# A change to a kernel

A Trainium2 kernel in Tile. Each change is traced through the code before it is run; then its result is given, and at the end why.

## The inputs

From the reference program:

~~~python
D_MODEL = 1024
BATCH = 1
SEQ = 1024
DEPTH = 1
DEC_BATCH = 8
DEC_SEQ = 16
PAST_LEN = 256
CHUNK = 64
D_SSM = 512
SSM_GROUP = 16
N_SSM_GROUPS = D_SSM // SSM_GROUP
SSM_STATE = 64
D_POOL = 256
POOL_WINDOWS = (2, 4, 8, 16)
N_POOL_GROUPS = len(POOL_WINDOWS)
POOL_GROUP = D_POOL // N_POOL_GROUPS
POOL_BUF = max(POOL_WINDOWS) - 1
N_MEM = 256
MEM_HEADS = 4
D_MEM = 256
MEM_HEAD_DIM = D_MEM // MEM_HEADS
D_MIX = D_SSM + D_POOL + D_MEM
N_BRANCH = 3
D_FF = 2816
CONV_W = 3
EPS = 1e-6
DT_MIN = 1e-3
DT_MAX = 1e-1
kernel_name = "hybrid_streaming_encoder_step"
F32 = jnp.float32
~~~

The reference program's inputs, by name, type and shape:

~~~text
x_prompt: float32 [1, 1024, 1024]
x_sample: float32 [8, 16, 1024]
mem_prompt: float32 [1, 256, 1024]
cache_mem_k: float32 [1, 8, 256, 4, 64]
cache_mem_v: float32 [1, 8, 256, 4, 64]
state_ssm_re: float32 [1, 8, 32, 64]
state_ssm_im: float32 [1, 8, 32, 64]
state_pool: float32 [1, 8, 15, 256]
state_conv: float32 [1, 8, 2, 2816]
g_pre1: float32 [1, 1024]
w_in: float32 [1, 1024, 1024]
ssm_lam_re: float32 [1, 32, 64]
ssm_lam_im: float32 [1, 32, 64]
ssm_log_dt: float32 [1, 32]
ssm_b_re: float32 [1, 32, 64, 16]
ssm_b_im: float32 [1, 32, 64, 16]
ssm_c_re: float32 [1, 32, 16, 64]
ssm_c_im: float32 [1, 32, 16, 64]
ssm_d: float32 [1, 512]
w_glu: float32 [1, 512, 512]
b_glu: float32 [1, 512]
w_pool: float32 [1, 4, 64, 64]
pool_scale: float32 [1, 256]
g_mem: float32 [1, 1024]
w_mem_k: float32 [1, 1024, 256]
w_mem_v: float32 [1, 1024, 256]
w_gate: float32 [1, 1024, 3072]
b_gate: float32 [1, 3072]
w_br_ssm: float32 [1, 512, 1024]
w_br_pool: float32 [1, 256, 1024]
w_br_mem: float32 [1, 256, 1024]
w_out: float32 [1, 1024, 1024]
g_post1: float32 [1, 1024]
g_pre2: float32 [1, 1024]
w_ffn_up: float32 [1, 1024, 5632]
w_dw: float32 [1, 3, 2816]
b_dw: float32 [1, 2816]
w_ffn_down: float32 [1, 2816, 1024]
g_post2: float32 [1, 1024]
~~~

## The kernel

This version passes the check below. Parts that the changes do not touch are left out, as marked.

~~~python
from contextlib import ExitStack
import concourse.bass as bass
import concourse.tile as tile
from concourse import mybir
from concourse.masks import make_identity
F32 = mybir.dt.float32
F32R = mybir.dt.float32r
I32 = mybir.dt.int32
AF = mybir.ActivationFunctionType
OP = mybir.AluOpType
AX = mybir.AxisListType
PSUM = bass.MemoryType.PSUM
DRAM = bass.MemoryType.DRAM
NT = 1152
NFF = 22
EPS = 1e-6
NSG = 6
V_GPRE1, V_GPRE2, V_GMEM, V_BGATE, V_BGLU = 0, 8, 16, 24, 48
V_PSCALE, V_D, V_WDW, V_BDW, V_GPOST1, V_GPOST2, V_N = 52, 54, 58, 124, 146, 154, 162
C_INV, C_INVW, C_E16, C_N = 0, 32, 34, 50
LOG2E = 1.4426950408889634
LN2_HI, LN2_LO = 0.693145751953125, 1.42860682030941723212e-6
INV2PI = 0.15915494309189535
PI2_1, PI2_2, PI2_3 = 6.28125, 1.93500518798828125e-3, 3.0199159819567e-7
RMAGIC = 12582912.0
class K:
    def __init__(self, tc, ctx, I, O, dbg=None):
        self.tc, self.nc, self.ctx, self.I, self.O = tc, tc.nc, ctx, I, O
        self.dbg = dbg or {}
        self.const = ctx.enter_context(tc.tile_pool(name="const", bufs=1))
        self.mp = ctx.enter_context(tc.tile_pool(name="m", bufs=9))
        self.raw = ctx.enter_context(tc.tile_pool(name="raw", bufs=3))
        self.w1 = ctx.enter_context(tc.tile_pool(name="w1", bufs=6))
        self.dram = ctx.enter_context(tc.tile_pool(name="dram", bufs=1, space=DRAM))
        self.ps = ctx.enter_context(tc.tile_pool(name="ps", bufs=4, space=PSUM))
    def pc(self):
        return self.ps.tile([128, 512], F32, tag="c", name="pc")
    def sm(self):
        return self.ps.tile([128, 512], F32, tag="s", name="ps")
    def mtile(self, shape, dt=F32, name="mt"):
        return self.mp.tile(shape, dt, tag="m", name=name)
    def rawtile(self, shape, name="rawt"):
        return self.raw.tile(shape, F32, tag="raw", name=name)
    def dump(self, name, ap):
        if name in self.dbg:
            self.nc.sync.dma_start(self.dbg[name], ap)
    def split(self, hi, lo, src, eng=None):
        nc = self.nc
        nc.scalar.activation(hi, src, AF.Copy)
        (eng or nc.vector).tensor_sub(lo, src, hi)
    def load_raw(self, src, shape=(128, 8, 128)):
        r = self.rawtile(list(shape))
        self.nc.sync.dma_start(r, src)
        return r
    def load_w(self, src, shape=(128, 8, 128), pool=None, tag="w", dst=None, r=None):
        pool = pool or self.w1
        if r is None:
            r = self.load_raw(src, shape)
        if dst is None:
            dst = [pool.tile(list(shape), F32R, tag=tag, name=n) for n in ("whi", "wlo")]
        self.split(dst[0], dst[1], r)
        return dst
    def rsqrt(self, pool, ss, n):
        nc = self.nc
        v = pool.tile([128, n], F32, tag="rs_v", name="rs_v", bufs=2)
        nc.vector.tensor_scalar(v, ss, 1.0 / 1024, EPS, op0=OP.mult, op1=OP.add)
        y = pool.tile([128, n], F32, tag="rs_y", name="rs_y", bufs=2)
        t = pool.tile([128, n], F32, tag="rs_t", name="rs_t", bufs=2)
        ti, yi = t.bitcast(I32), y.bitcast(I32)
        nc.vector.tensor_scalar(ti, v.bitcast(I32), 1, None, op0=OP.logical_shift_right)
        nc.vector.tensor_scalar(yi, ti, -1, 1597463007, op0=OP.mult, op1=OP.add)
        for _ in range(3):
            nc.vector.scalar_tensor_tensor(t, y, -0.5, y, op0=OP.mult, op1=OP.mult)
            nc.vector.tensor_mul(t, t, v)
            nc.vector.scalar_tensor_tensor(y, t, 1.5, y, op0=OP.add, op1=OP.mult)
        return y
    def row_bcast(self, pool, rs, n, bank=None):
        nc = self.nc
        d = pool.tile([128, n, 128], F32, tag="tmp", name="diag")
        nc.vector.tensor_mul(d, self.ident[:, None, :].to_broadcast([128, n, 128]),
                             rs[:, :, None].to_broadcast([128, n, 128]))
        b = (self.sm() if bank is None else bank)[:, 0:n * 128]
        nc.tensor.matmul(b, self.ones, d.rearrange("p t n -> p (t n)"), start=True, stop=True)
        return b
    def mm3(self, out, whi, wlo, xhi, xlo, start, stop):
        nc = self.nc
        nc.tensor.matmul(out, whi, xhi, start=start, stop=False)
        nc.tensor.matmul(out, whi, xlo, start=False, stop=False)
        nc.tensor.matmul(out, wlo, xhi, start=False, stop=stop)
    def consts(self):
        nc, c = self.nc, self.const
        self.vec = c.tile([128, V_N], F32, name="vec")
        nc.scalar.dma_start(self.vec, self.I["vec"])
        self.cst = c.tile([128, C_N], F32, name="cst")
        nc.scalar.dma_start(self.cst, self.I["cst"])
        self.ident = c.tile([128, 128], F32, name="ident")
        make_identity(nc, self.ident)
        self.ones = c.tile([128, 128], F32, name="ones")
        nc.gpsimd.memset(self.ones, 1.0)
    def feat_split(self, x, hi, lo, col, ks):
        nc = self.nc
        for k in ks:
            g = self.vec[:, col + k:col + k + 1]
            nc.scalar.activation(hi[:, k, :], x[:, k, :], AF.Copy, scale=g)
            nc.vector.scalar_tensor_tensor(lo[:, k, :], x[:, k, :], g, hi[:, k, :], op0=OP.mult, op1=OP.subtract)
    def feat_rms(self, P, x, n, engs):
        nc = self.nc
        ss = self.sm()[:, 0:n]
        for a in range(4):
            sq = P.tile([128, 2, n * 128], F32, tag="sq", name="sq")
            xa = x[:, 2 * a:2 * a + 2]
            if engs[a] is nc.scalar:
                nc.scalar.activation(sq, xa, AF.Square)
            else:
                engs[a].tensor_mul(sq, xa, xa)
            for k in range(2):
                for t in range(n):
                    nc.tensor.matmul(ss[:, t:t + 1], sq[:, k, t * 128:t * 128 + 128], self.ones[:, 0:1],
                                     start=(a, k, t) == (0, 0, 0), stop=(a, k, t) == (3, 1, n - 1))
        return self.rsqrt(P, ss, n)
    def h_load(self, c):
        x = self.mtile([128, 8, 384], F32, "xT")
        for a in range(4):
            self.nc.sync.dma_start(x[:, 2 * a:2 * a + 2], self.I["xT"][c][:, 2 * a:2 * a + 2])
        return x
    def h_split(self, x):
        hi = self.mtile([128, 8, 384], F32R, "hhi")
        lo = self.mtile([128, 8, 384], F32R, "hlo")
        self.hhi.append(hi)
        self.hlo.append(lo)
        self.feat_split(x, hi, lo, V_GPRE1, range(8))
    def h_rms(self, P, c, x, engs):
        rs = self.feat_rms(P, x, 3, engs)
        self.nc.scalar.activation(self.rb[:, c, :], self.row_bcast(P, rs, 3), AF.Copy)
    def proj(self, w, c, nk, xhi, xlo, wk=0, bank=None):
        whi, wlo = w
        b = (self.pc() if bank is None else bank)[:, 0:384]
        for kt in range(nk):
            self.mm3(b, whi[:, wk + kt, :], wlo[:, wk + kt, :], xhi(kt, c), xlo(kt, c), kt == 0, kt == nk - 1)
        return b
    def hx(self):
        return (lambda kt, c: self.hhi[c][:, kt, :]), (lambda kt, c: self.hlo[c][:, kt, :])
    @staticmethod
    def ch(c):
        return slice(c * 384, c * 384 + 384)
    def z_tile(self, w, c):
        return self.proj(w, c, 8, *self.hx())
    def scaled(self, P, c, b):
        sg = P.tile([128, 384], F32, tag="sg", name="sg")
        self.nc.vector.tensor_mul(sg, b, self.rb[:, c, :])
        return sg
    @staticmethod
    def pieces(c):
        return (((0, 2, 0, 144, 0), (2, 1, 0, 96, 288)),
                ((2, 1, 96, 144, 0), (3, 2, 0, 144, 48), (5, 1, 0, 48, 336)),
                ((5, 1, 48, 144, 0), (6, 2, 0, 144, 96)))[c]
    def mem_load(self):
        x = self.mtile([128, 8, 256], F32, "mem")
        for a in range(2):
            self.nc.sync.dma_start(x[:, 4 * a:4 * a + 4], self.I["memT"][:, 4 * a:4 * a + 4])
        return x
    def mem_prep(self, P, x):
        nc = self.nc
        mhi = self.mtile([128, 8, 256], F32R, "mhi")
        mlo = self.mtile([128, 8, 256], F32R, "mlo")
        self.feat_split(x, mhi, mlo, V_GMEM, range(8))
        rs = self.feat_rms(P, x, 2, [nc.gpsimd] * 4)
        rsm = P.tile([128, 2], F32, tag="rsm", name="rsm")
        nc.vector.tensor_copy(rsm, rs)
        rbs = P.tile([128, 256], F32, tag="find", name="rbs")
        nc.scalar.activation(rbs, self.row_bcast(P, rsm, 2), AF.Copy)
        return mhi, mlo, rsm, rbs
    def mem_kv(self, P, mem, nm, ws):
        nc = self.nc
        mhi, mlo, rs, rbs = mem
        kvs = P.tile([128, 2, 256], F32, tag="tmp", name="kvs")
        kv = [self.sm()[:, 0:256] for _ in range(2)]
        for h in range(2):
            whi, wlo = ws[h]
            for o in range(2):
                sl = slice(o * 128, o * 128 + 128)
                for k in range(4):
                    kt = 4 * h + k
                    if nm == "mk":
                        self.mm3(kv[o], whi[:, k, sl], wlo[:, k, sl], mhi[:, kt, :], mlo[:, kt, :], kt == 0, kt == 7)
                    else:
                        self.mm3(kv[o], mhi[:, kt, sl], mlo[:, kt, sl], whi[:, k, :], wlo[:, k, :], kt == 0, kt == 7)
        for o in range(2):
            if nm == "mk":
                nc.vector.tensor_mul(kvs[:, o, :], kv[o], rbs)
            else:
                nc.scalar.activation(kvs[:, o, :], kv[o], AF.Copy, scale=rs[:, o:o + 1])
        nc.sync.dma_start(self.O[nm], kvs)
    def start(self, P, pair, done):
        nc = self.nc
        self.hhi, self.hlo = [], []
        sh = (128, 4, 256)
        I = self.I
        V, G = nc.vector, nc.gpsimd
        x0 = self.h_load(0)
        rw = [self.load_raw(I["w_in"][m]) for m in pair]
        xm = self.mem_load()
        w = [self.load_w(None, r=rw[0])]
        self.h_split(x0)
        w.append(self.load_w(None, r=rw[1]))
        self.h_rms(P, 0, x0, (V, G, V, G))
        for i in range(2):
            done(pair[i], 0, self.z_tile(w[i], 0))
        x1 = self.h_load(1)
        wk = [self.load_w(I["w_mk"][h], sh) for h in range(2)]
        mem = self.mem_prep(P, xm)
        self.mem_kv(P, mem, "mk", wk)
        self.h_split(x1)
        self.h_rms(P, 1, x1, [G] * 4)
        for i in range(2):
            done(pair[i], 1, self.z_tile(w[i], 1))
        x2 = self.h_load(2)
        wv = [self.load_w(I["w_mv"][h], sh) for h in range(2)]
        self.mem_kv(P, mem, "mv", wv)
        self.h_split(x2)
        self.h_rms(P, 2, x2, [G] * 4)
        for i in range(2):
            done(pair[i], 2, self.z_tile(w[i], 2))
    def ssm_params(self, P):
        nc = self.nc
        V = nc.vector
        self.pp = pp = P
        par = pp.tile([128, 3, 16], F32, name="par", tag="par")
        nc.scalar.dma_start(par, self.I["lam"])
        lr, li = par[:, 0, :], par[:, 1, :]
        self.sm_n = 0
        def T(shape=(128, 16)):
            self.sm_n += 1
            return pp.tile(list(shape), F32, name=f"pr{self.sm_n}", tag=f"pr{self.sm_n}", bufs=1)
        ni = T()
# ... lines 236 to 248 left out
        dt, mag, x = T(), T(), T()
        V.tensor_copy(x, par[:, 2, :])
        exp(dt, x)
        V.tensor_mul(x, lr, dt)
# ... lines 253 to 256 left out
        V.tensor_scalar(tn, th, INV2PI, RMAGIC, op0=OP.mult, op1=OP.add)
# ... lines 258 to 264 left out
        nc.scalar.activation(sc, sc, AF.Sin)
        sn, cs = sc[:, 0], sc[:, 1]
        self.PW = PW = T((128, 2, 9, 16))
        V.memset(PW[:, 0, 8, :], 1.0)
        V.memset(PW[:, 1, 8, :], 0.0)
        V.tensor_mul(PW[:, 0, 7, :], mag, cs[:, 0, :])
        V.tensor_mul(PW[:, 1, 7, :], mag, sn[:, 0, :])
        t1, t2 = T((128, 4, 16)), T((128, 4, 16))
        def cpow(dst, src, by):
            n = dst[1] - dst[0]
            d, s = slice(9 - dst[1], 9 - dst[0]), slice(9 - src[1], 9 - src[0])
            by = 8 - by
            br = PW[:, 0, by:by + 1, :].to_broadcast([128, n, 16])
            bi = PW[:, 1, by:by + 1, :].to_broadcast([128, n, 16])
            V.tensor_mul(t1[:, :n], PW[:, 0, s], br)
            V.tensor_mul(t2[:, :n], PW[:, 1, s], bi)
            V.tensor_sub(PW[:, 0, d], t1[:, :n], t2[:, :n])
            V.tensor_mul(t1[:, :n], PW[:, 0, s], bi)
            V.tensor_mul(t2[:, :n], PW[:, 1, s], br)
            V.tensor_add(PW[:, 1, d], t1[:, :n], t2[:, :n])
# ... lines 285 to 306 left out
        self.bc = bc = P.tile([128, 4, 16, 16], F32, tag="bc", name="bc")
        nc.sync.dma_start(bc, self.I["bc"])
        tm = P.tile([128, 576], F32, tag="tg", name="tm")[:, :512].rearrange("p (i b c) -> p i b c", i=2, b=16)
        G = nc.gpsimd
        zr = z[:, 0, :, None].to_broadcast([128, 16, 16])
        zi = z[:, 1, :, None].to_broadcast([128, 16, 16])
        G.tensor_mul(tm[:, 0], bc[:, 1], zi)
        G.tensor_mul(tm[:, 1], bc[:, 0], zi)
# ... lines 315 to 318 left out
        self.bb = bc[:, 0:2]
        self.w8 = (cs[:, 1, :], sn[:, 1, :])
        self.h0 = P.tile([128, 2, 16, 8], F32, tag="h0", name="h0")
        nc.sync.dma_start(self.h0, self.I["st"])
        self.fin = P.tile([128, 2, 16], F32, tag="fin", name="fin")
        self.find = P.tile([128, 2, 16, 8], F32, tag="find", name="find")
        self.dump("PW", PW)
        self.dump("bb", self.bb)
        self.ar = [self.mtile([128, 3072], F32, f"ar{i}") for i in range(3)]
    def ssm_table(self, P, q):
        V = self.nc.vector
        bq = slice(4 * q, 4 * q + 4)
        W = self.ar[2][:, 1024 * (q % 2):1024 * (q % 2) + 1024].rearrange("p (i b k) -> p i b k", i=2, b=4)
        for i in range(2):
            V.tensor_copy(W[:, i, :, 0], self.w8[i][:, bq])
        L = 1
        while L < 128:
            br = W[:, 0, :, L - 1:L].to_broadcast([128, 4, L])
            bi = W[:, 1, :, L - 1:L].to_broadcast([128, 4, L])
            a = P.tile([128, 256], F32, tag="tw", name="wa")[:, :4 * L].rearrange("p (b k) -> p b k", b=4)
            b = P.tile([128, 256], F32, tag="tw", name="wb")[:, :4 * L].rearrange("p (b k) -> p b k", b=4)
            s, d = slice(0, L), slice(L, 2 * L)
            V.tensor_mul(a, W[:, 0, :, s], br)
            V.tensor_mul(b, W[:, 1, :, s], bi)
# ... lines 343 to 348 left out
    def ssm_prep(self, P, q):
        nc = self.nc
        G, V = nc.gpsimd, nc.vector
        bq = slice(4 * q, 4 * q + 4)
        PW = self.PW
        def pw(i, t0, n):
            return PW[:, i, t0:t0 + n, bq].rearrange("p t b -> p b t")[:, :, :, None].to_broadcast([128, 4, n, 16])
        def cf(a, n):
            return a[:, bq, None, :].to_broadcast([128, 4, n, 16])
        br, bi = cf(self.bb[:, 0], 8), cf(self.bb[:, 1], 8)
        BA = self.ar[2][:, 2048:3072].rearrange("p (i b t c) -> p i b t c", i=2, b=4, t=8)
        tm = P.tile([128, 576], F32, tag="tg", name="tg")[:, :512].rearrange("p (b t c) -> p b t c", b=4, t=8)
# ... lines 361 to 367 left out
        CA = P.tile([128, 2, 4, 9, 16], F32, tag="CA", name="CA")
        tm = P.tile([128, 576], F32, tag="tg", name="tg").rearrange("p (b t c) -> p b t c", b=4, t=9)
# ... lines 370 to 376 left out
        BAT = ar[:, 0:1024].rearrange("p (b i n) -> p b i n", b=4, i=2)
# ... lines 378 to 400 left out
        gs = P.tile([128, 128], F32, tag="gs", name="gs")
# ... lines 402 to 404 left out
        DG = self.DG[q]
        nc.sync.dma_start(DG[0:8].rearrange("s c (g d) -> (c g) s d", g=8), gs.rearrange("p (s c) -> p s c", s=8))
        Ts = P.tile([128, 8, 128], F32, tag="CA", name="Ts")
# ... lines 408 to 411 left out
    def ssm_main(self, P, q, D, prep):
        nc = self.nc
        G, V = nc.gpsimd, nc.vector
        BAT, Cs, Tq, W = prep
        U = P.tile([128, 8, 144], F32, tag="U", name="U")
# ... lines 417 to 429 left out
        def tmp(n=512, w=4):
            return P.tile([128, 576], F32, tag="tmp", name="tmp")[:, :n].rearrange("p (b k) -> p b k", b=w)
        Vt = P.tile([128, 2, 4, 128], F32, tag="V", name="V")
# ... lines 433 to 440 left out
        R = tmp()
# ... lines 442 to 444 left out
        Y = Vt
# ... lines 446 to 448 left out
        Xs = P.tile([128, 4, 2, 144], F32, tag="Xs", name="Xs")
# ... lines 450 to 462 left out
        sm = P.tile([128, 4, 4, 8], F32, tag="sd", name="sd")
# ... lines 464 to 479 left out
        Yo = P.tile([128, 8, 144], F32, tag="Yo", name="Yo")
# ... lines 481 to 489 left out
        DY = self.dram.tile([8, 16, 8, 144], F32, tag="DY", name="DY", bufs=4)
        nc.sync.dma_start(DY.rearrange("o c g k -> (o c) g k"), Yo)
        return DY
    def ssm_out(self, P):
        nc = self.nc
        nc.scalar.dma_start(self.O["ssm_p"], self.fin)
        nc.scalar.dma_start(self.O["ssm_s"], self.find)
    def pool_load(self, P, pb):
        nc = self.nc
        E = P.tile([128, 8, 162], F32, tag="U", name="E")
        nc.gpsimd.memset(E[:, :, 0:2], 0.0)
        sp = P.tile([128, 8, 8, 2], F32, tag="pst", name="pst")
        nc.sync.dma_start(sp, self.I["pst"][pb])
        D = self.Dz[4 + pb].rearrange("j p k -> p j k")
        nc.sync.dma_start(E[:, :, 2:130], D[:, :, 0:128])
        dz = P.tile([128, 8, 16], F32, tag="pst", name="dz")
# ... lines 506 to 512 left out
    def shift_add(self, out, x, s, rows=slice(0, 128)):
        V = self.nc.vector
        if s < 8:
            V.tensor_add(out[rows, s:8, :], x[rows, s:8, :], x[rows, 0:8 - s, :])
            V.tensor_add(out[rows, 0:s, 1:162], x[rows, 0:s, 1:162], x[rows, 8 - s:8, 0:161])
        else:
            V.tensor_add(out[rows, :, 1:162], x[rows, :, 1:162], x[rows, :, 0:161])
    def pool_branch(self, P, pb, E):
        nc = self.nc
        V, G = nc.vector, nc.gpsimd
        def grow(src, s, rows=slice(0, 128)):
            t = P.tile([128, 8, 162], F32, tag={2: "Xs", 4: "Yo"}.get(s, "U"), name=f"S{s}")
            G.memset(t[rows, :, 0:1], 0.0)
            self.shift_add(t, src, s, rows)
            return t
        diff = P.tile([128, 8, 144], F32, tag="Xs" if pb else "Yo", name="diff")
        def fin(S, rows):
            w = self.cst[rows, C_INVW + pb:C_INVW + pb + 1]
            tab = self.cst[rows, C_INV + 16 * pb:C_INV + 16 * pb + 16].rearrange("p (j k) -> p j k", j=8)
            V.tensor_mul(S[rows, :, 2:4], S[rows, :, 2:4], tab)
            V.tensor_sub(diff[rows, :, 0:2], S[rows, :, 2:4], E[rows, :, 2:4])
            V.scalar_tensor_tensor(diff[rows, :, 2:128], S[rows, :, 4:130], w, E[rows, :, 4:130], op0=OP.mult, op1=OP.subtract)
            for k in range(2):
                V.scalar_tensor_tensor(diff[rows, :, 128 + k:144:2], S[rows, :, 132 + k:162:4], w,
                                       E[rows, :, 132 + k:162:4], op0=OP.mult, op1=OP.subtract)
        lo, hi = slice(0, 64), slice(64, 128)
# ... lines 539 to 552 left out
        wp = P.tile([128, 128], F32, tag="gs", name="wp")
        nc.sync.dma_start(wp, self.I["w_pool"][pb])
        for c in range(3):
            b = self.sm()[:, 0:384]
            nc.tensor.matmul(b, wp, df[:, self.ch(c)], start=True, stop=True)
            yp = P.tile([128, 384], F32, tag="tmp", name="ypool")
            nc.scalar.activation(yp, b, AF.Copy, scale=self.vec[:, V_PSCALE + pb:V_PSCALE + pb + 1])
            nc.sync.dma_start(self.Dpool[pb][:, self.ch(c)], yp)
    def attention_decode(self, P):
        nc = self.nc
        cq = P.tile([128, 768], F32, tag="CA", name="cq")
# ... lines 564 to 574 left out
        for b in range(8):
            if b % 2 == 0:
                ck = P.tile([128, 2, 2, 256], F32, tag="U", name="ck")
# ... lines 578 to 583 left out
        mx = P.tile([128, 4], F32, tag="mxd", name="mx")
# ... lines 585 to 587 left out
        rs = P.tile([128, 4], F32, tag="rsum", name="rsum")
        p = P.tile([128, 4, 256], F32, tag="bc", name="pd")
        for h in range(4):
            nc.scalar.activation(p[:, h, :], sc[h // 2][:, h % 2, :], AF.Exp, bias=mx[:, h:h + 1], scale=0.125,
                                 accum_out=rs[:, h:h + 1])
        nc.vector.reciprocal(rs, rs)
        nc.vector.tensor_mul(p, p, rs[:, :, None].to_broadcast([128, 4, 256]))
        PT = P.tile([128, 4, 2, 128], F32, tag="V", name="PT")
        for a in range(2):
            t = self.sm().rearrange("p (h m l) -> p h m l", h=2, m=2)
            for h in range(2):
                for m in range(2):
                    nc.tensor.transpose(t[:, h, m, :], p[:, 2 * a + h, m * 128:(m + 1) * 128], self.ident)
            nc.vector.tensor_copy(PT[:, 2 * a:2 * a + 2], t)
        yield
        od = self.sm().rearrange("p (b h s) -> p b h s", b=8, h=2)
        for b in range(8):
            if b % 2 == 0:
                cv = P.tile([128, 2, 2, 256], F32, tag="U", name="cv")
                nc.sync.dma_start(cv, self.I["cv"][b // 2])
            for hp in range(2):
                for m in range(2):
                    nc.tensor.matmul(od[:, b, hp, :], cv[:, b % 2, m, hp * 128:hp * 128 + 128],
                                     PT[:, 2 * (b // 4) + hp, m, 32 * (b % 4):32 * (b % 4) + 32], start=m == 0, stop=m == 1)
        ot = P.tile([128, 2, 8, 16], F32, tag="tmp", name="otd")
        for hp in range(2):
            for e in range(2):
                es = slice(64 * e, 64 * e + 64)
                nc.vector.tensor_copy(ot[es, hp].rearrange("p j (b k) -> p b j k", k=2),
                                      od[es, :, hp, 16 * e:16 * e + 16].rearrange("p b (j k) -> p b j k", k=2))
# ... lines 618 to 620 left out
    def attention(self, P, pools):
        nc = self.nc
        a0, a1 = [self.mtile([128, 3072], F32R, f"at{i}") for i in range(2)]
        a2 = self.mtile([128, 3072], F32, "at2")
        Qh = a0[:, 0:2048].rearrange("p (h j k) -> p h j k", h=2, j=8)
        Ql = a1[:, 0:2048].rearrange("p (h j k) -> p h j k", h=2, j=8)
# ... lines 627 to 630 left out
        r = P.tile([128, 2, 256], F32, tag="tmp", name="kr")
        nc.sync.dma_start(r, self.O["mk"])
        self.split(Kh, Kl, r)
        for hp in range(2):
            r = P.tile([128, 8, 128], F32, tag="U", name="qr")
            nc.sync.dma_start(r, self.Dq[hp].rearrange("p (j k) -> p j k", j=8)[:, :, 0:128])
            self.split(Qh[:, hp], Ql[:, hp], r)
        r = P.tile([128, 2, 2, 2, 64], F32, tag="tmp", name="vr")
        nc.sync.dma_start(r.rearrange("p m a e d -> p m (a e d)"), self.O["mv"])
        nc.gpsimd.memset(a2[:, 0:1024], 1.0)
        vh = va.rearrange("p m (a e) d -> p m a e d", e=2)
        for e in range(2):
            nc.gpsimd.tensor_copy(vh[:, :, :, e, 64 * e:64 * e + 64], r[:, :, :, e, :])
        sel = P.tile([4, 4, 128], F32R, tag="tg", name="sel")
        nc.vector.tensor_copy(sel, self.ident[0:4, 0:4, None].to_broadcast([4, 4, 128]))
        mx = P.tile([128, 8, 2, 2], F32, tag="mx", name="mx")
        mT = a1[0:4, 2048:3072].rearrange("p (j k) -> p j k", j=8)
        for j in range(8):
            sc = [self.sm().rearrange("p (h m) -> p h m", h=2) for _ in range(2)]
            for e in range(2):
                es = slice(64 * e, 64 * e + 64)
                for hp in range(2):
                    nc.tensor.matmul(sc[e][:, hp, :], Qh[es, hp, j, :], Kh[es, hp, :], start=True, stop=True)
                nc.vector.tensor_reduce(mx[:, j, e, :], sc[e], axis=AX.X, op=OP.max)
            if j == 3:
                next(dec)
        for g in range(2):
            t = self.sm()
            for j in range(4):
                nc.tensor.transpose(t[0:4, j * 128:j * 128 + 128], mx[:, 4 * g + j].rearrange("p e h -> p (e h)"), self.ident)
            nc.scalar.activation(mT[:, 4 * g:4 * g + 4], t[0:4].rearrange("p (j k) -> p j k", j=4), AF.Copy, scale=-1.0)
        next(dec)
        pools[0]()
        n = 0
        for g in range(2):
            gs = slice(4 * g, 4 * g + 4)
            for hp in range(2):
                yt = P.tile([128, 4, 128], F32, tag="tmp", name="yt")
                yf = yt.rearrange("p j k -> p (j k)")
                for e in range(2):
                    es, zs = slice(64 * e, 64 * e + 64), slice(64 - 64 * e, 128 - 64 * e)
                    pT = a2[:, 1024 + 1024 * (n % 2):2048 + 1024 * (n % 2)].rearrange("p (m l) -> p m l", m=2)
                    n += 1
                    for m in range(2):
                        s = self.sm()
                        ms = slice(128 * m, 128 * m + 128)
                        nc.tensor.matmul(s, Kh[es, hp, ms], Qh[es, hp, gs], start=True, stop=False)
                        nc.tensor.matmul(s, Kh[es, hp, ms], Ql[es, hp, gs], start=False, stop=False)
                        nc.tensor.matmul(s, Kl[es, hp, ms], Qh[es, hp, gs], start=False, stop=False)
                        nc.tensor.matmul(s, sel[:, 2 * e + hp, :], mT[:, gs], start=False, stop=True)
                        nc.scalar.activation(pT[:, m, :], s, AF.Exp, scale=0.125)
                    o = self.sm()
                    for m in range(2):
                        nc.tensor.matmul(o, va[:, m, 2 * hp + e, :], pT[:, m, :], start=m == 0, stop=m == 1)
                    nc.vector.reciprocal(yf[es], o[zs])
                    nc.vector.tensor_mul(yf[es], o[es], yf[es])
# ... lines 687 to 690 left out
    def phase1(self):
        nc, tc = self.nc, self.tc
        D = self.dram
        self.Dmem = D.tile([2, 128, NT], F32, name="Dmem")
        self.Dpool = D.tile([2, 128, NT], F32, name="Dpool")
        self.Dz = [D.tile([8, 128, 144], F32, name=f"Dz{m}") for m in range(6)]
        self.DG = [D.tile([16, 16, 128], F32, name=f"DG{q}") for q in range(4)]
        self.Dq = D.tile([2, 128, NT], F32, name="Dq")
        self.Dsg = D.tile([8 + NSG, 3, 128, 384], F32, name="Dsg")
        self.rbs = ExitStack()
        self.rb = self.rbs.enter_context(tc.tile_pool(name="rb", bufs=1)).tile([128, 3, 384], F32, name="rb")
        with ExitStack() as ctx:
            def pool(name, bufs):
                return ctx.enter_context(tc.tile_pool(name=name, bufs=bufs))
            P = _Multi(pool("p1", 1), {"U": pool("p1u", 2), "tmp": pool("p1m", 2), "sg": pool("p1s", 3),
                                       "tw": pool("p1w", 2), "pst": pool("p1t", 2)})
            P.alias = {"sq": "U"}
            def done(m, c, b):
                sg = self.scaled(P, c, b)
                if m >= 6:
                    nc.sync.dma_start(self.Dq[m - 6][:, self.ch(c)], sg)
                    return
                for j, n, k0, k1, col in self.pieces(c):
                    nc.sync.dma_start(self.Dz[m][j:j + n, :, k0:k1].rearrange("j p k -> p j k"),
                                      sg[:, col:col + n * (k1 - k0)].rearrange("p (j k) -> p j k", j=n))
            def z(m):
                w = self.load_w(self.I["w_in"][m])
                for c in range(3):
                    done(m, c, self.z_tile(w, c))
            zero = P.tile([128, 128], F32, tag="gs", name="zero")
            nc.gpsimd.memset(zero, 0.0)
            for q in range(4):
                nc.scalar.dma_start(self.DG[q][8:16].rearrange("s c n -> (s c) n"), zero)
            self.pout = P.tile([128, 2, 8, 18], F32, tag="pout", name="pout")
            self.start(P, (0, 1), done)
            self.ssm_params(P)
            for m in (2, 3, 6, 7, 4, 5):
                z(m)
            self.DY = []
            prep = [self.ssm_prep(P, q) for q in range(2)]
            for q in range(4):
                self.DY.append(self.ssm_main(P, q, self.Dz[q], prep[q]))
                if q < 2:
                    prep.append(self.ssm_prep(P, q + 2))
            self.ssm_out(P)
            def pools(pb):
                self.pool_branch(P, pb, self.pool_load(P, pb))
            self.attention(P, [lambda: pools(0), lambda: pools(1)])
            nc.sync.dma_start(self.O["pool"], self.pout)
            for f in range(8 + NSG):
                m = 8 + f if f < 8 else f - 8
                with tc.high_priority():
                    gw = self.load_w(self.I["w_gate"][m])
                for c in range(3):
                    b = self.proj(gw, c, 8, *self.hx())
                    with tc.high_priority():
                        nc.sync.dma_start(self.Dsg[f, c], self.gate(P, m, b, c))
    def gate(self, P, m, b, c):
        sg = self.scaled(P, c, b)
        self.nc.scalar.activation(sg, sg, AF.Sigmoid, bias=self.vec[:, V_BGATE + m:V_BGATE + m + 1])
        return sg
    def load_gate(self, P, f, c):
        sg = P.tile([128, 384], F32, tag="pl", name="sgl")
        self.nc.sync.dma_start(sg, self.Dsg[f, c])
        return sg
    def load_op(self, P, D, nk, c, ssm=False):
        op = []
        for k in range(nk):
            r = self.rawtile([128, 384], "br")
            if ssm:
                for j, n, k0, k1, col in self.pieces(c):
                    for i in range(n):
                        self.nc.sync.dma_start(r[:, col + 144 * i:col + 144 * i + k1 - k0],
                                               D[k][7 - j - i, :, :, k0:k1].rearrange("c g k -> (c g) k"))
            else:
                self.nc.sync.dma_start(r, D[k][:, self.ch(c)])
            op.append(self.split_op(P, r))
        return op
    def split_op(self, P, r):
        t = [P.tile([128, 384], F32R, tag="op", name=n) for n in ("ohi", "olo")]
        self.split(t[0], t[1], r)
        return t
    @staticmethod
    def opx(op):
        return (lambda kt, c: op[c][kt][0]), (lambda kt, c: op[c][kt][1])
    def glu(self, P, w, c):
        nc = self.nc
        y = self.load_op(P, self.DY, 4, c, ssm=True)
        out = []
        for o in range(4):
            b = self.proj(w[o // 2], c, 4, lambda kt, c: y[kt][0], lambda kt, c: y[kt][1], wk=4 * (o % 2))
            sg = P.tile([128, 384], F32, tag="sg", name="sg")
            nc.scalar.activation(sg, b, AF.Sigmoid, bias=self.vec[:, V_BGLU + o:V_BGLU + o + 1])
            ys = P.tile([128, 384], F32, tag="pl", name="ys")
            nc.gpsimd.tensor_add(ys, y[o][0].bitcast(F32), y[o][1].bitcast(F32))
            nc.vector.tensor_mul(sg, ys, sg)
            out.append(self.split_op(P, sg))
        return out
    def branch(self, P, gw, bw, nk, wk, g, f, c, x):
        if gw is None:
            sg = self.load_gate(P, 8 + f, c)
        else:
            sg = self.gate(P, 8 * g + f, self.proj(gw, c, 8, *self.hx()), c)
        b = self.proj(bw, c, nk, *x, wk=wk, bank=self.sm())
        m = self.merged[c][:, f, :]
        if g == 2:
            self.nc.vector.tensor_mul(m, b, sg)
        else:
            self.nc.vector.tensor_mul(sg, b, sg)
            self.nc.gpsimd.tensor_add(m, m, sg)
    def phase_g(self):
        nc, tc = self.nc, self.tc
        with ExitStack() as ctx:
            def pool(name, bufs):
                return ctx.enter_context(tc.tile_pool(name=name, bufs=bufs, reuse_waits="tile"))
            P = _Multi(pool("gp", 1), {"op": pool("gop", 30), "sg": pool("gsg", 4), "pl": pool("gpl", 3)})
            om, op = [], []
            for c in range(3):
                om.append(self.load_op(P, self.Dmem, 2, c))
                op.append(self.load_op(P, self.Dpool, 2, c))
            om, op = self.opx(om), self.opx(op)
            self.merged = [self.mtile([128, 8, 384], F32, f"mg{c}") for c in range(3)]
            for f in range(8):
                gw = self.load_w(self.I["w_gate"][16 + f])
                if f % 2 == 0:
                    bw = self.load_w(self.I["w_bmp"][f // 2])
                for c in range(3):
                    self.branch(P, gw, bw, 2, 4 * (f % 2), 2, f, c, om)
                    b = self.proj(bw, c, 2, *op, wk=4 * (f % 2) + 2, bank=self.sm())
                    sp = self.load_gate(P, f, c)
                    nc.vector.tensor_mul(sp, b, sp)
                    m = self.merged[c][:, f, :]
                    nc.gpsimd.tensor_add(m, m, sp)
            w = [self.load_w(self.I["w_glu"][i]) for i in range(2)]
            os = self.opx([self.glu(P, w, c) for c in range(3)])
            for f0 in range(0, 8, 2):
                gw = []
                for f in (f0, f0 + 1):
                    gw.append(None if f < NSG else self.load_w(self.I["w_gate"][f]))
                    if f == f0:
                        bw = self.load_w(self.I["w_brs"][f // 2])
                for f, c in ([(f, c) for f in (f0, f0 + 1) for c in range(3)] if f0 < 6 else
                             [(f, c) for c in range(3) for f in (f0, f0 + 1)]):
                    self.branch(P, gw[f - f0], bw, 4, 4 * (f - f0), 0, f, c, os)
    def phase_o(self):
        nc, tc = self.nc, self.tc
        V, G = nc.vector, nc.gpsimd
        self.Dx2 = self.dram.tile([3, 8, 128, 384], F32, name="Dx2")
        self.h2hi, self.h2lo = [], []
        with ExitStack() as ctx:
            def pool(name, bufs):
                return ctx.enter_context(tc.tile_pool(name=name, bufs=bufs, reuse_waits="tile"))
            P = _Multi(pool("o", 1), {"wm": pool("owm", 6), "sq": pool("osq", 2), "ssa": pool("oss", 2), "x": pool("ox", 4)})
            mh = []
            for c in range(3):
                hi = self.mtile([128, 8, 384], F32R, "mhi")
                lo = self.mtile([128, 8, 384], F32R, "mlo")
                for k in range(8):
                    self.split(hi[:, k, :], lo[:, k, :], self.merged[c][:, k, :])
                mh.append((hi, lo))
                if c == 0:
                    ws = [self.load_w(self.I["w_out"][f], pool=self.w1 if f < 3 else self.w2 if f < 5 else P,
                                      tag="wm" if f >= 5 else "w") for f in range(8)]
            def sumsq(f, src, ss):
                if f == 0:
                    nc.scalar.activation(ss, src, AF.Square)
                else:
                    sq = P.tile([128, 384], F32, tag="sq", name="sq")
                    nc.scalar.activation(sq, src, AF.Square)
                    G.tensor_add(ss, ss, sq)
            def rms_row(ss):
                s3 = self.sm()[:, 0:3]
                for t in range(3):
                    nc.tensor.matmul(s3[:, t:t + 1], ss[:, t * 128:t * 128 + 128], self.ones[:, 0:1], start=True, stop=True)
                return self.row_bcast(P, self.rsqrt(P, s3, 3), 3)
            for c in range(3):
                oT = self.merged[c]
                ss = P.tile([128, 384], F32, tag="ssa", name="ssa")
# ... lines 869 to 873 left out
                ss2 = P.tile([128, 384], F32, tag="ssa", name="ss2")
                for f in range(8):
                    if f % 2 == 0:
                        x = P.tile([128, 2, 384], F32, tag="x", name="x")
# ... lines 878 to 893 left out
    def phase_f(self):
        nc, tc = self.nc, self.tc
        V, G = nc.vector, nc.gpsimd
        self.yacc = [self.mtile([128, 8, 384], F32, f"yacc{c}") for c in range(3)]
        hx = (lambda kt, c: self.h2hi[c][:, kt, :]), (lambda kt, c: self.h2lo[c][:, kt, :])
        with ExitStack() as ctx:
            def pool(name, bufs):
                return ctx.enter_context(tc.tile_pool(name=name, bufs=bufs, reuse_waits="tile"))
            P = _Multi(pool("f", 1), {"ax": pool("fa", 2), "act": pool("fact", 4), "cv": pool("fcv", 2)})
            P.alias = {"sq": "ax", "tmp": "fin"}
            cst = P.tile([128, NFF, 2, 8], F32, tag="cst", name="cstate")
            nc.sync.dma_start(cst, self.I["cstate"])
            stash = P.tile([128, NFF, 2, 17], F32, tag="stash", name="stash")
            class S:
                pass
            def begin(ff):
                s = S()
                s.ff = ff
                s.aw = self.load_w(self.I["w_up"][ff])
                s.gw = self.load_w(self.I["w_up"][NFF + ff])
                s.dw = None
                s.ax = P.tile([128, 10, 144], F32, tag="ax", name="ax")
                s.t = P.tile([128, NT], F32, tag="cv", name="cv")
                s.hi = None
                s.g = {}
                return s
            def wd(s, k):
                return self.vec[:, V_WDW + k * NFF + s.ff:V_WDW + k * NFF + s.ff + 1]
            def up_a(s, c):
                ab = self.proj(s.aw, c, 8, *hx)
                axf = s.ax.rearrange("p j k -> p (j k)")
                nc.scalar.activation(axf[:, 288 + c * 384:672 + c * 384], ab, AF.Copy)
                nc.scalar.activation(s.t[:, self.ch(c)], ab, AF.Identity, scale=wd(s, 2),
                                     bias=self.vec[:, V_BDW + s.ff:V_BDW + s.ff + 1])
            def conv(s):
                ax, t = s.ax, s.t
                axf = ax.rearrange("p j k -> p (j k)")
                G.tensor_copy(ax[:, 0:2, 1:144], ax[:, 8:10, 0:143])
                G.memset(ax[:, 0:2, 0:1], 0.0)
                G.tensor_copy(ax[:, 0:2, 128:144:2], cst[:, s.ff])
                G.tensor_copy(stash[:, s.ff], ax[:, 8:10, 127:144])
                V.scalar_tensor_tensor(t, axf[:, 0:1152], wd(s, 0), t, op0=OP.mult, op1=OP.add)
                V.scalar_tensor_tensor(t, axf[:, 144:1296], wd(s, 1), t, op0=OP.mult, op1=OP.add)
                nc.scalar.activation(t, t, AF.Gelu_apprx_tanh)
                s.dw = self.load_w(self.I["w_down"][s.ff], (128, 1024), pool=self.w2)
            def up_g(s, c):
                s.g[c] = self.proj(s.gw, c, 8, *hx)
            def act(s, c):
                if s.hi is None:
                    s.hi = P.tile([128, NT], F32R, tag="act", name="ahi")
                    s.lo = P.tile([128, NT], F32R, tag="act", name="alo")
                t, ch = s.t, self.ch(c)
                V.tensor_mul(t[:, ch], t[:, ch], s.g[c])
                self.split(s.hi[:, ch], s.lo[:, ch], t[:, ch])
            def down(ss, c, f):
                b = self.sm()[:, 0:384]
                fs = slice(f * 128, f * 128 + 128)
                for i, s in enumerate(ss):
                    self.mm3(b, s.dw[0][:, fs], s.dw[1][:, fs], s.hi[:, self.ch(c)], s.lo[:, self.ch(c)],
                             i == 0, i == len(ss) - 1)
                dst = self.yacc[c][:, f, :]
                if ss[0].ff == 0:
                    nc.scalar.activation(dst, b, AF.Copy)
                else:
                    V.tensor_add(dst, dst, b)
            def final_sum(c, last):
                y = self.yacc[c]
                sa = {}
                sb = P.tile([128, 2, 384], F32, tag="stash", name="ssf")
                for f in range(8):
# ... lines 964 to 969 left out
                    sq = P.tile([128, 384], F32, tag="sq", name="sq")
# ... lines 971 to 978 left out
            def final_out(c):
# ... lines 980 to 984 left out
                for f in range(8):
                    if f % 2 == 0:
                        if c < 2:
                            x2 = self.w1.tile([128, 2, 384], F32, tag="w", name="x2r")
                        elif f < 6:
                            x2 = self.rawtile([128, 2, 384], "x2r")
                        else:
                            x2 = P.tile([128, 2, 384], F32, tag="cv", name="x2r")
# ... lines 993 to 1043 left out
            def gate(c):
                for s in last:
                    up_g(s, c)
                    act(s, c)
# ... lines 1048 to 1055 left out
class _Multi:
    def __init__(self, base, by_tag):
        self.base, self.by, self.alias = base, by_tag, {}
    def tile(self, shape, dt, tag=None, name=None, bufs=None):
        tag = self.alias.get(tag, tag)
        p = self.by.get(tag, self.base)
        kw = {"bufs": bufs} if bufs else {}
        return p.tile(shape, dt, tag=tag, name=name, **kw)
def emit(tc, I, O, dbg=None, stop=99):
    with ExitStack() as ctx:
# ... lines 1066 to 1075 left out
        with tc.tile_pool(name="w2", bufs=4, reuse_waits="tile") as w2:
# ... lines 1077 to 1081 left out
def _rows():
    import numpy as np
    r = np.zeros((8, 144), np.int64)
    for j in range(8):
        r[j, :128] = 8 * np.arange(128) + j
        k = np.arange(16)
        r[j, 128:] = 1024 + (k // 2) * 16 + 8 * (k % 2) + j
    return r.ravel()
# ... lines 1090 to 1100 left out
    def cols(v):
        return v.reshape(-1, 128).T
# ... lines 1103 to 1106 left out
    cst = np.zeros((128, C_N), f)
# ... lines 1108 to 1116 left out
    def wt(w):
        kk, m = w.shape
        return c(w.reshape(kk // 128, 128, m // 128, 128).transpose(2, 1, 0, 3))
    def grp(w, n):
        m = w.shape[0]
        return c(w.reshape(m // n, n, *w.shape[1:]).transpose(0, 2, 1, 3, 4).reshape(m // n, 128, n * w.shape[2], 128))
    w_in = a["w_in"][0].copy()
# ... lines 1124 to 1139 left out
    def gn(v):
        v = v.reshape(16, 128, *v.shape[2:])
        return v.swapaxes(0, 1)
    lam = [a["ssm_lam_re"][0], a["ssm_lam_im"][0], np.repeat(a["ssm_log_dt"][0][:, None], 64, axis=1)]
# ... lines 1144 to 1157 left out
_OUT = {"y": (3, 8, 128, 384), "mk": (128, 2, 256), "mv": (128, 2, 256), "ssm_p": (128, 2, 16),
# ... lines 1159 to 1164 left out
    mk = r["mk"].reshape(2, 64, 2, 256).transpose(3, 2, 0, 1)
    mv = r["mv"].transpose(1, 0, 2)
    def ung(v):
        v = v.swapaxes(0, 1)
        return v.reshape(32, 64, *v.shape[2:])
    sp = [c(ung(r["ssm_p"][:, i]))[None, None] for i in range(2)]
    ss = [c(ung(r["ssm_s"][:, i]).transpose(2, 0, 1))[None] for i in range(2)]
# ... lines 1172 to 1176 left out
    cs = cv[:, :, :, 2::2].transpose(3, 2, 1, 0).reshape(8, 2, 2816)
# ... lines 1178 to 1180 left out
def kernel(**inputs):
    import concourse.bacc as bacc
    from concourse.bass_utils import run_bass_kernel_spmd
    nc = bacc.Bacc("TRN2", target_bir_lowering=False, num_devices=1)
    arrays = _layout(inputs)
    I = {n: nc.dram_tensor(f"in_{n}", a.shape, mybir.dt.from_np(a.dtype), kind="ExternalInput").ap()
         for n, a in arrays.items()}
    O = {n: nc.dram_tensor(f"out_{n}", s, F32, kind="ExternalOutput").ap() for n, s in _OUT.items()}
    with tile.TileContext(nc, schedule_with_timeline_sim=True) as tc:
        emit(tc, I, O)
    r = run_bass_kernel_spmd(nc, [{f"in_{n}": a for n, a in arrays.items()}], core_ids=[0])
    return _unlayout({n: r.results[0][f"out_{n}"] for n in _OUT})
~~~

## The check

Each version is built for the chip and then run in the instruction-level simulator with its race detector on. The run must end, and the outputs must be finite and agree with the reference within bounds. A version can fail by a data race, a semaphore race, a deadlock, NaN or inf, wrong values, a read of memory that it has not written, or a refusal by the build. The simulator fills memory that was never written with NaN and refuses most reads of bytes that still belong to an earlier tile. Tile gives a tile its slot at its first write; tiles of one tag take their slots in the order in which the code first writes them, while other ready work may be reordered; a deadlock over slots is found when the kernel is built.

## Change 1, to the kernel above

~~~diff
--- before.py
+++ after.py
@@ -92,7 +92,6 @@
         self.vec = c.tile([128, V_N], F32, name="vec")
         nc.scalar.dma_start(self.vec, self.I["vec"])
         self.cst = c.tile([128, C_N], F32, name="cst")
-        nc.scalar.dma_start(self.cst, self.I["cst"])
         self.ident = c.tile([128, 128], F32, name="ident")
         make_identity(nc, self.ident)
         self.ones = c.tile([128, 128], F32, name="ones")
@@ -103,35 +102,38 @@
             g = self.vec[:, col + k:col + k + 1]
             nc.scalar.activation(hi[:, k, :], x[:, k, :], AF.Copy, scale=g)
             nc.vector.scalar_tensor_tensor(lo[:, k, :], x[:, k, :], g, hi[:, k, :], op0=OP.mult, op1=OP.subtract)
-    def feat_rms(self, P, x, n, engs):
-        nc = self.nc
-        ss = self.sm()[:, 0:n]
+    def feat_sums(self, P, x, n, ss, tags):
+        nc = self.nc
+        sq = [P.tile([128, 2, n * 128], F32, tag=t, name="sq") for t in tags]
         for a in range(4):
-            sq = P.tile([128, 2, n * 128], F32, tag="sq", name="sq")
             xa = x[:, 2 * a:2 * a + 2]
-            if engs[a] is nc.scalar:
-                nc.scalar.activation(sq, xa, AF.Square)
+            if a == 1:
+                nc.vector.tensor_mul(sq[a], xa, xa)
             else:
-                engs[a].tensor_mul(sq, xa, xa)
-            for k in range(2):
-                for t in range(n):
-                    nc.tensor.matmul(ss[:, t:t + 1], sq[:, k, t * 128:t * 128 + 128], self.ones[:, 0:1],
-                                     start=(a, k, t) == (0, 0, 0), stop=(a, k, t) == (3, 1, n - 1))
-        return self.rsqrt(P, ss, n)
-    def h_load(self, c):
-        x = self.mtile([128, 8, 384], F32, "xT")
-        for a in range(4):
+                nc.scalar.activation(sq[a], xa, AF.Square)
+            if a % 2:
+                nc.gpsimd.tensor_add(sq[a - 1], sq[a - 1], sq[a])
+        with self.tc.high_priority():
+            nc.vector.tensor_add(sq[0], sq[0], sq[2])
+            s = sq[0][:, 0]
+            nc.vector.tensor_add(s, s, sq[0][:, 1])
+        for t in range(n):
+            nc.tensor.matmul(ss[:, t:t + 1], s[:, t * 128:t * 128 + 128], self.ones[:, 0:1], start=True, stop=True)
+    def h_load(self, c, ks=range(4), x=None):
+        if x is None:
+            x = self.mtile([128, 8, 384], F32, "xT")
+        for a in ks:
             self.nc.sync.dma_start(x[:, 2 * a:2 * a + 2], self.I["xT"][c][:, 2 * a:2 * a + 2])
         return x
-    def h_split(self, x):
-        hi = self.mtile([128, 8, 384], F32R, "hhi")
-        lo = self.mtile([128, 8, 384], F32R, "hlo")
-        self.hhi.append(hi)
-        self.hlo.append(lo)
-        self.feat_split(x, hi, lo, V_GPRE1, range(8))
-    def h_rms(self, P, c, x, engs):
-        rs = self.feat_rms(P, x, 3, engs)
-        self.nc.scalar.activation(self.rb[:, c, :], self.row_bcast(P, rs, 3), AF.Copy)
+    def h_tiles(self):
+        self.hhi.append(self.mtile([128, 8, 384], F32R, "hhi"))
+        self.hlo.append(self.mtile([128, 8, 384], F32R, "hlo"))
+    def h_split(self, x, ks=range(8)):
+        self.feat_split(x, self.hhi[-1], self.hlo[-1], V_GPRE1, ks)
+    def h_rows(self, P, rs, cs):
+        with self.tc.high_priority():
+            for i, c in enumerate(cs):
+                self.nc.scalar.activation(self.rb[:, c, :], self.row_bcast(P, rs[:, 3 * i:3 * i + 3], 3), AF.Copy)
     def proj(self, w, c, nk, xhi, xlo, wk=0, bank=None):
         whi, wlo = w
         b = (self.pc() if bank is None else bank)[:, 0:384]
@@ -159,21 +161,25 @@
         for a in range(2):
             self.nc.sync.dma_start(x[:, 4 * a:4 * a + 4], self.I["memT"][:, 4 * a:4 * a + 4])
         return x
-    def mem_prep(self, P, x):
+    def mem_split(self, x):
         nc = self.nc
         mhi = self.mtile([128, 8, 256], F32R, "mhi")
         mlo = self.mtile([128, 8, 256], F32R, "mlo")
-        self.feat_split(x, mhi, mlo, V_GMEM, range(8))
-        rs = self.feat_rms(P, x, 2, [nc.gpsimd] * 4)
+        for a in range(2):
+            ks = slice(4 * a, 4 * a + 4)
+            nc.gpsimd.tensor_mul(x[:, ks], x[:, ks],
+                                 self.vec[:, V_GMEM + 4 * a:V_GMEM + 4 * a + 4, None].to_broadcast([128, 4, 256]))
+            self.split(mhi[:, ks], mlo[:, ks], x[:, ks], nc.gpsimd)
+        return mhi, mlo
+    def mem_rows(self, P, rs):
+        nc = self.nc
         rsm = P.tile([128, 2], F32, tag="rsm", name="rsm")
         nc.vector.tensor_copy(rsm, rs)
         rbs = P.tile([128, 256], F32, tag="find", name="rbs")
         nc.scalar.activation(rbs, self.row_bcast(P, rsm, 2), AF.Copy)
-        return mhi, mlo, rsm, rbs
-    def mem_kv(self, P, mem, nm, ws):
-        nc = self.nc
-        mhi, mlo, rs, rbs = mem
-        kvs = P.tile([128, 2, 256], F32, tag="tmp", name="kvs")
+        return rsm, rbs
+    def mem_kv(self, mem, nm, ws):
+        mhi, mlo = mem
         kv = [self.sm()[:, 0:256] for _ in range(2)]
         for h in range(2):
             whi, wlo = ws[h]
@@ -185,6 +191,10 @@
                         self.mm3(kv[o], whi[:, k, sl], wlo[:, k, sl], mhi[:, kt, :], mlo[:, kt, :], kt == 0, kt == 7)
                     else:
                         self.mm3(kv[o], mhi[:, kt, sl], mlo[:, kt, sl], whi[:, k, :], wlo[:, k, :], kt == 0, kt == 7)
+        return kv
+    def mem_out(self, P, nm, kv, rs, rbs):
+        nc = self.nc
+        kvs = P.tile([128, 2, 256], F32, tag="tmp", name="kvs")
         for o in range(2):
             if nm == "mk":
                 nc.vector.tensor_mul(kvs[:, o, :], kv[o], rbs)
@@ -196,37 +206,56 @@
         self.hhi, self.hlo = [], []
         sh = (128, 4, 256)
         I = self.I
-        V, G = nc.vector, nc.gpsimd
-        x0 = self.h_load(0)
-        rw = [self.load_raw(I["w_in"][m]) for m in pair]
+        x0 = self.h_load(0, (0,))
+        rw = [self.load_raw(I["w_in"][pair[0]])]
+        self.h_load(0, (1, 2, 3), x0)
+        rw.append(self.load_raw(I["w_in"][pair[1]]))
+        x1 = self.h_load(1)
         xm = self.mem_load()
+        ss = self.sm()
+        self.h_tiles()
+        self.h_split(x0, (0, 1))
         w = [self.load_w(None, r=rw[0])]
-        self.h_split(x0)
+        self.h_split(x0, range(2, 8))
+        b = [(0, 0, self.z_tile(w[0], 0))]
         w.append(self.load_w(None, r=rw[1]))
-        self.h_rms(P, 0, x0, (V, G, V, G))
+        b.append((1, 0, self.z_tile(w[1], 0)))
+        self.feat_sums(P, x0, 3, ss[:, 0:3], ("U", "U", "CA", "V"))
+        self.h_tiles()
+        self.h_split(x1)
+        b += [(i, 1, self.z_tile(w[i], 1)) for i in range(2)]
+        wk = [self.load_w(I["w_mk"][0], sh)]
+        x2 = self.h_load(2)
+        self.feat_sums(P, x1, 3, ss[:, 3:6], ("U", "U", "CA", "V"))
+        with self.tc.high_priority():
+            rs = self.rsqrt(P, ss[:, 0:6], 6)
+        self.h_rows(P, rs, (0, 1))
+        for i, c, bank in b:
+            done(pair[i], c, bank)
+        ss = self.sm()
+        self.feat_sums(P, xm, 2, ss[:, 0:2], ("U", "U", "CA", "V"))
+        mem = self.mem_split(xm)
+        wk.append(self.load_w(I["w_mk"][1], sh))
+        k = self.mem_kv(mem, "mk", wk)
+        self.h_tiles()
+        self.h_split(x2)
+        b = [self.z_tile(w[i], 2) for i in range(2)]
+        wv = [self.load_w(I["w_mv"][h], sh) for h in range(2)]
+        self.feat_sums(P, x2, 3, ss[:, 2:5], ("U", "U", "CA", "V"))
+        with self.tc.high_priority():
+            rs = self.rsqrt(P, ss[:, 0:5], 5)
+        self.h_rows(P, rs[:, 2:5], (2,))
+        rsm = self.mem_rows(P, rs[:, 0:2])
+        self.mem_out(P, "mk", k, *rsm)
         for i in range(2):
-            done(pair[i], 0, self.z_tile(w[i], 0))
-        x1 = self.h_load(1)
-        wk = [self.load_w(I["w_mk"][h], sh) for h in range(2)]
-        mem = self.mem_prep(P, xm)
-        self.mem_kv(P, mem, "mk", wk)
-        self.h_split(x1)
-        self.h_rms(P, 1, x1, [G] * 4)
-        for i in range(2):
-            done(pair[i], 1, self.z_tile(w[i], 1))
-        x2 = self.h_load(2)
-        wv = [self.load_w(I["w_mv"][h], sh) for h in range(2)]
-        self.mem_kv(P, mem, "mv", wv)
-        self.h_split(x2)
-        self.h_rms(P, 2, x2, [G] * 4)
-        for i in range(2):
-            done(pair[i], 2, self.z_tile(w[i], 2))
+            done(pair[i], 2, b[i])
+        self.mem_out(P, "mv", self.mem_kv(mem, "mv", wv), *rsm)
     def ssm_params(self, P):
         nc = self.nc
         V = nc.vector
         self.pp = pp = P
         par = pp.tile([128, 3, 16], F32, name="par", tag="par")
-        nc.scalar.dma_start(par, self.I["lam"])
+        nc.sync.dma_start(par, self.I["lam"])
         lr, li = par[:, 0, :], par[:, 1, :]
         self.sm_n = 0
         def T(shape=(128, 16)):
@@ -719,10 +748,11 @@
                     done(m, c, self.z_tile(w, c))
             zero = P.tile([128, 128], F32, tag="gs", name="zero")
             nc.gpsimd.memset(zero, 0.0)
-            for q in range(4):
-                nc.scalar.dma_start(self.DG[q][8:16].rearrange("s c n -> (s c) n"), zero)
             self.pout = P.tile([128, 2, 8, 18], F32, tag="pout", name="pout")
             self.start(P, (0, 1), done)
+            nc.sync.dma_start(self.cst, self.I["cst"])
+            for q in range(4):
+                nc.sync.dma_start(self.DG[q][8:16].rearrange("s c n -> (s c) n"), zero)
             self.ssm_params(P)
             for m in (2, 3, 6, 7, 4, 5):
                 z(m)
~~~

### Trace

1. The hunks in order.
 - `consts`: the load of `cst` goes. It returns in `phase1` after `start`, on the sync queue.
 - `feat_rms` becomes `feat_sums`: four `sq` tiles under tags U, U, CA, V, folded by adds, then n one-column matmuls into a caller's PSUM bank.
 - `h_load` can load in parts. `h_tiles`, `h_split` and `h_rows` replace the old `h_split` and `h_rms`.
 - `mem_prep` becomes `mem_split` (in-place scale on GpSimd) and `mem_rows`. `mem_kv` is split into `mem_kv` and `mem_out`.
 - `start` is reordered, holding four "c" banks until `rb` exists.
 - `lam` and the zero rows of `DG` move to sync.

2. Sum arithmetic. `gpsimd.tensor_add(sq[a - 1], sq[a - 1], sq[a])` runs at a=1 (sq0 += sq1) and a=3 (sq2 += sq3). Vector then does sq0 += sq2 and `s += sq[0][:, 1]`. Tile a covers k=2a and 2a+1, so slot 0 ends with k=0,2,4,6 plus k=1,3,5,7, all eight. The matmul over 128 partitions with `ones[:, 0:1]` gives the 1024-feature sum for token t*128+i, in the same layout as before. For n=2 the shapes are [128,2,256] and t=0,1. The values agree up to rounding.

3. Do the `start=True` matmuls in one bank destroy each other? The Trainium skill (PSUM page) says `first_mm` clears bits over the bank and not the data. Each column is a complete one-matmul group, so nothing accumulates afterwards. Columns 0:3 stay intact while 3:6 are written. Later, 0:2 (memory) and 2:5 (chunk 2) cover exactly `ss[:, 0:5]`; the first bank covers `ss[:, 0:6]`. No unwritten column is read.

4. Row factors. `h_rows(P, rs, (0, 1))` slices 0:3 and 3:6. The second call receives `rs[:, 2:5]` with i=0, so 0:3 of that slice is chunk 2. `mem_rows` gets `rs[:, 0:2]`, the memory columns. `row_bcast` receives three and two columns with matching n. `rsqrt` tiles grow to [128,6], 24 bytes, with `bufs=2` and only two calls in `start`.

5. Tag "m", nine slots. First writes: x0, x1, xm, hhi0, hlo0, hhi1, hlo1, x2, mhi, mlo, hhi2, hlo2. Through mhi there are nine. mlo needs one free slot: x0's last readers are its split and sums, both earlier in the code and dependent on no later tile. hhi2 takes x1's. hlo2 takes xm's, whose readers are the memory sums and `mem_split`; these need only mhi and mlo. Live then: six h tiles, mhi, mlo, x2, which is nine. After `start` the three `ar` tiles use x2, mhi and mlo. It fits without a cycle.

6. Tag "w", six slots. w0, w1 and wk0 take six. wk1 needs two more while w0 and w1 live until chunk 2. Can wk0 be released before wk1 exists? `mem_kv` loops `for h in range(2)` outermost, so `ws[0]` is last read by the h=0 matmuls, which need mhi, mlo and kv banks only. That frees wk0 for wk1. wv0 and wv1 then need four slots: wk1 frees two after h=1, and w0, w1 free four after the chunk 2 projections. Those projections need hhi2, hlo2 and "c" banks, none behind wv. Raw tiles use three slots and each is released by its own split, so the waits only chain backwards.

7. Tag "c", four banks. `b` holds (0,0), (1,0), (0,1), (1,1), exactly four. They are released by `done`, which reads `rb` chunks 0 and 1. Do those factors need a fifth "c" bank? No: sums and broadcasts use `self.sm()`, tag "s". Chunk 2's projections come after the `done` loop. `sg` has three slots freed by its DMAs.

8. Tag "s", four banks: ss1, rb0, rb1, ss2, kv0, kv1, rb2, rbm, then two for mv. kv0 takes ss1's bank after the first `rsqrt` has read it; kv1 takes rb0's. rb2 uses rb1's after its activation. rbm needs ss2 or rb2 released; the second `rsqrt` reads ss2 and a scalar activation reads rb2, neither depending on rbm. kv0 and kv1 close at `mem_out`, after `rbs`. The mv banks follow from ss2 and rb2. High priority cannot turn this round, because first writes within a tag keep code order.

9. The new `sq` storage. [128,2,384] F32 is 3072 bytes. U holds 5184 (`E`), CA 4608, V 4096, so none grows. U has two slots for sq0 and sq1. CA and V have one each: sq2 is released after Vector's add, sq3 after GpSimd's. In CA and V the following call waits on those reads only. The "tmp" order is diag0, diag1, diag2, diagm, then kvs twice, over two slots; each diag ends at its own matmul.

10. `mem_split` overwrites xm. Could the sums see scaled data? `feat_sums(P, xm, ...)` is issued before `mem_split(xm)`, so the four square reads are a tracked write-after-read; Tile makes all semaphores. The columns are V_GMEM 16:20 and 20:24 for k 0:4 and 4:8, the old `col + k`. The operands are SBUF, which GpSimd may read. GpSimd now writes `mlo` as F32R through `split(..., nc.gpsimd)`; Vector did the like before. The Trainium skill does not say anything against float32r on GpSimd for this op. A builder objection is the residual uncertainty.

11. PSUM consumers: `rsqrt`, `h_rows`, `mem_rows`, `mem_out` and `scaled` run on Vector or Scalar, never GpSimd. `rsqrt` takes one PSUM input in `tensor_scalar`. Squares on Scalar, Vector and GpSimd adds touch SBUF only. Each Vector op has at most one PSUM tensor.

12. Moved loads. `cst` is printed as read in `pool_branch`, after `start`; `ssm_params` and `ssm_prep` also run afterwards. `emit` is partly left out, so a read there cannot be judged. `zero` (tag gs) is written before `start`, and its slot remains held until the DMAs on sync finish; no gs tile is used inside `start`. `DG` rows 8:16 are written before any `ssm_prep`. `vec` and `ident` keep their writers.

13. Names and signatures. `mem_rows` returns (rsm, rbs) and `mem_out(P, "mk", k, *rsm)` matches. `mem_kv` uses no `nc`. `V` and `G` are no longer used in `start`. `self.hhi[-1]` is the current chunk at each `h_split`, and each `z_tile` index has been appended. `self.tc` exists. `done(pair[i], c, bank)` unpacks triples in order.

14. Weighing: no fault was reached. The tightest places are the four held "c" banks, closed by using tag "s" for everything `rb` needs, and the wk1 slots, closed by the outer h loop. The riskiest new access is the in-place scaling of xm, closed by its position after `feat_sums`. The forecast is a pass, with small doubt on the F32R write by GpSimd and on unseen lines.

Verdict before the run: it passes the check (chance of passing: 86 in 100).

### Result

The version passed the check.

## Why change 1 passed

A near version read memory that it had not written, or went out of bounds:

~~~text
RuntimeError: Attempt to read data for sbuf tensor rb_100 (id: 10) accessed memory that's uninitialized
~~~

From that version to this one (the hunks that bear on the fault; 6 others are left out):

~~~diff
--- before.py
+++ after.py
@@ -133,8 +131,8 @@
     def h_split(self, x, ks=range(8)):
         self.feat_split(x, self.hhi[-1], self.hlo[-1], V_GPRE1, ks)
-    def h_rms(self, P, c, x):
-        rs = self.feat_rms(P, x, 3)
+    def h_rows(self, P, rs, cs):
         with self.tc.high_priority():
-            self.nc.scalar.activation(self.rb[:, c, :], self.row_bcast(P, rs, 3), AF.Copy)
+            for i, c in enumerate(cs):
+                self.nc.scalar.activation(self.rb[:, c, :], self.row_bcast(P, rs[:, 3 * i:3 * i + 3], 3), AF.Copy)
     def proj(self, w, c, nk, xhi, xlo, wk=0, bank=None):
         whi, wlo = w
@@ -207,28 +213,42 @@
         x1 = self.h_load(1)
         xm = self.mem_load()
+        ss = self.sm()
         self.h_tiles()
         self.h_split(x0, (0, 1))
         w = [self.load_w(None, r=rw[0])]
         self.h_split(x0, range(2, 8))
-        done(pair[0], 0, self.z_tile(w[0], 0))
+        b = [(0, 0, self.z_tile(w[0], 0))]
         w.append(self.load_w(None, r=rw[1]))
-        done(pair[1], 0, self.z_tile(w[1], 0))
-        self.h_rms(P, 0, x0)
+        b.append((1, 0, self.z_tile(w[1], 0)))
+        self.feat_sums(P, x0, 3, ss[:, 0:3], ("U", "U", "CA", "V"))
         self.h_tiles()
         self.h_split(x1)
-        wk = [self.load_w(I["w_mk"][h], sh) for h in range(2)]
+        b += [(i, 1, self.z_tile(w[i], 1)) for i in range(2)]
+        wk = [self.load_w(I["w_mk"][0], sh)]
         x2 = self.h_load(2)
-        for i in range(2):
-            done(pair[i], 1, self.z_tile(w[i], 1))
-        self.h_rms(P, 1, x1)
-        mem = self.mem_prep(P, xm)
-        self.mem_kv(P, mem, "mk", wk)
+        self.feat_sums(P, x1, 3, ss[:, 3:6], ("U", "U", "CA", "V"))
+        with self.tc.high_priority():
+            rs = self.rsqrt(P, ss[:, 0:6], 6)
+        self.h_rows(P, rs, (0, 1))
+        for i, c, bank in b:
+            done(pair[i], c, bank)
+        ss = self.sm()
+        self.feat_sums(P, xm, 2, ss[:, 0:2], ("U", "U", "CA", "V"))
+        mem = self.mem_split(xm)
+        wk.append(self.load_w(I["w_mk"][1], sh))
+        k = self.mem_kv(mem, "mk", wk)
         self.h_tiles()
         self.h_split(x2)
+        b = [self.z_tile(w[i], 2) for i in range(2)]
         wv = [self.load_w(I["w_mv"][h], sh) for h in range(2)]
+        self.feat_sums(P, x2, 3, ss[:, 2:5], ("U", "U", "CA", "V"))
+        with self.tc.high_priority():
+            rs = self.rsqrt(P, ss[:, 0:5], 5)
+        self.h_rows(P, rs[:, 2:5], (2,))
+        rsm = self.mem_rows(P, rs[:, 0:2])
+        self.mem_out(P, "mk", k, *rsm)
         for i in range(2):
-            done(pair[i], 2, self.z_tile(w[i], 2))
-        self.h_rms(P, 2, x2)
-        self.mem_kv(P, mem, "mv", wv)
+            done(pair[i], 2, b[i])
+        self.mem_out(P, "mv", self.mem_kv(mem, "mv", wv), *rsm)
     def ssm_params(self, P):
         nc = self.nc
~~~

The easiest place to break was the row factors. `done` calls `scaled`, which computes `self.nc.vector.tensor_mul(sg, b, self.rb[:, c, :])`, so chunk c of `rb` must be written earlier in the code.

The near version called `done(pair[0], 0, self.z_tile(w[0], 0))` before `self.h_rms(P, 0, x0)`, and likewise called `done` for chunks 1 and 2 before their `h_rms`. Its message names `rb_100` as uninitialized. It names no instruction, so the first read is likely chunk 0's. By the language's dependency tracking, an access takes its data dependencies only on accesses traced before it; a later write is no producer for an earlier read, and high priority cannot make it one.

This version keeps the projections in `b` and calls `self.h_rows(P, rs, (0, 1))` ahead of the loop with `done(pair[i], c, bank)`. `self.h_rows(P, rs[:, 2:5], (2,))` likewise precedes `done(pair[i], 2, b[i])`.

The delay holds four banks of tag "c", exactly its `bufs=4`. No cycle arises, because the sums and `row_bcast` take their banks from `self.sm()`, tag "s". The rule is that of the check (no read of unwritten memory) together with the code order.

On a chip. No chip run of this version is shown, and a pass in the simulator leaves that open.

The trace in hindsight. The forecast was right. Step 7 came nearest to the cause: it counted the four held banks and closed them by tag "s". Step 1 noted that they are held "until `rb` exists", but no step quoted `h_rows` ahead of `done`, and step 14 ranked the in-place scaling of `xm` as riskiest instead. The order that the near version broke was thus only half argued.

Step 8 is false in "The mv banks follow from ss2 and rb2". By its own count `rbm` already takes one of those two, so one remains, and the other mv bank comes from `rbm`'s or a released kv bank. No cycle follows.

The result settles step 10's doubt: the build accepted the F32R write by GpSimd. It also settles step 12's doubt over a `cst` read in left-out lines before the moved load.

To carry over. When a change defers or regroups the producer of a shared tile such as `rb`, check that every consumer, including one hidden in a callback, is written after it in the code, and that results held back meanwhile fit their tag's slots together with any that the producer needs of that tag.
